# Value projection moved ahead of the query/key projection, start-up transposes of x interleaved with its first weight unit, the first two weight splits shared between Pool and Vector, and the down-projection K tiles regrouped

A Trainium2 kernel in raw Bass, reviewed for correctness before it was run.

## The reference

~~~python
import math
import jax, jax.numpy as jnp
from jax import lax
import numpy as np
D_MODEL = 1024
BATCH = 1
SEQ = 512
DEPTH = 1
HEAD_DIM = 64
FOX_HEADS = 4
DIFF_HEADS = 4
DIL_HEADS = 8
FOX_W = FOX_HEADS * HEAD_DIM
DIFF_W = DIFF_HEADS * HEAD_DIM
DIL_W = DIL_HEADS * HEAD_DIM
MIX_W = FOX_W + DIFF_W + DIL_W
DIFF_QK_DIM = HEAD_DIM // 2
IN_COLS = 3 * MIX_W + FOX_HEADS
Q_BLOCK = 128
DIL_CONFIGS = ((128, 1), (512, 4), (2048, 16))
MEM_TOKENS = 256
MEM_HEADS = 4
MEM_HEAD_DIM = D_MODEL // MEM_HEADS
D_FF = 2816
CONV_WIDTH = 3
ALPHA = (2 * DEPTH) ** 0.25
BETA = (8 * DEPTH) ** -0.25
LN_EPS = 1e-5
NEG_INF = -1e30
FORGET_BIAS_INIT = 3.0
kernel_name = 'hybrid_fox_diff_dilated_postnorm_decoder'
def layer_norm(x, g, b):
    xf = x.astype(jnp.float32)
    mu = jnp.mean(xf, axis=-1, keepdims=True)
    var = jnp.mean(jnp.square(xf - mu), axis=-1, keepdims=True)
    y = (xf - mu) * lax.rsqrt(var + LN_EPS) * g.astype(jnp.float32) + b.astype(jnp.float32)
    return y.astype(x.dtype)
def rms_norm(x, g):
    xf = x.astype(jnp.float32)
    return xf * lax.rsqrt(jnp.mean(jnp.square(xf), axis=-1, keepdims=True) + LN_EPS) * g.astype(jnp.float32)
def alibi_slopes():
    n = DIFF_HEADS + DIL_HEADS
    slopes = 2.0 ** (-8.0 * np.arange(1, n + 1) / n)
    stride = n // DIFF_HEADS
    diff_sel = np.arange(0, n, stride)[:DIFF_HEADS]
    dil_sel = np.setdiff1d(np.arange(n), diff_sel)
    return (jnp.asarray(slopes[diff_sel], dtype=jnp.float32),
            jnp.asarray(slopes[dil_sel], dtype=jnp.float32))
def fox_attention(q, k, v, f_logit, b_f):
    B, S, H, Dh = q.shape
    log_f = jax.nn.log_sigmoid(f_logit.astype(jnp.float32) + b_f.astype(jnp.float32))
    c = jnp.cumsum(log_f, axis=1).transpose(0, 2, 1)
    kpos = jnp.arange(S)
    scale = Dh ** -0.5
    def block(i):
        start = i * Q_BLOCK
        qb = lax.dynamic_slice_in_dim(q, start, Q_BLOCK, axis=1)
        cb = lax.dynamic_slice_in_dim(c, start, Q_BLOCK, axis=2)
        s = jnp.einsum('bqhd,bkhd->bhqk', qb, k).astype(jnp.float32) * scale
        qpos = start + jnp.arange(Q_BLOCK)
        causal = kpos[None, :] <= qpos[:, None]
        s = jnp.where(causal, s + cb[..., :, None] - c[..., None, :], NEG_INF)
        p = jax.nn.softmax(s, axis=-1)
        return jnp.einsum('bhqk,bkhd->bqhd', p.astype(v.dtype), v)
    out = lax.map(block, jnp.arange(S // Q_BLOCK))
    return out.transpose(1, 0, 2, 3, 4).reshape(B, S, H, Dh)
def diff_attention(q, k, v, slopes, lam, norm_g, lam_init):
    B, S, H, Dh = v.shape
    kpos = jnp.arange(S)
    scale = DIFF_QK_DIM ** -0.5
    def block(i):
        start = i * Q_BLOCK
        qb = lax.dynamic_slice_in_dim(q, start, Q_BLOCK, axis=1)
        s = jnp.einsum('bqhcd,bkhcd->bhcqk', qb, k).astype(jnp.float32) * scale
        qpos = start + jnp.arange(Q_BLOCK)
        dist = qpos[:, None] - kpos[None, :]
        alibi = -slopes[:, None, None, None] * dist
        s = jnp.where(dist >= 0, s + alibi, NEG_INF)
        p = jax.nn.softmax(s, axis=-1)
        w = p[:, :, 0] - lam * p[:, :, 1]
        return jnp.einsum('bhqk,bkhd->bqhd', w.astype(v.dtype), v)
    out = lax.map(block, jnp.arange(S // Q_BLOCK))
    out = out.transpose(1, 0, 2, 3, 4).reshape(B, S, H, Dh)
    return (rms_norm(out, norm_g) * (1.0 - lam_init)).astype(v.dtype)
def strided_window_attention(q, k, v, slopes, window, dil):
    B, S, H, Dh = q.shape
    n_back = window // dil
    L = -(-S // dil)
    L = -(-L // Q_BLOCK) * Q_BLOCK
    Sp = L * dil
    nb = L // Q_BLOCK
    def strided(a):
        a = jnp.pad(a, ((0, 0), (0, Sp - S), (0, 0), (0, 0)))
        return a.reshape(B, L, dil, H, Dh).transpose(0, 2, 1, 3, 4).reshape(B, dil, nb, Q_BLOCK, H, Dh)
    def with_prev(a):
        prev = jnp.pad(a, ((0, 0), (0, 0), (1, 0), (0, 0), (0, 0), (0, 0)))[:, :, :-1]
        return jnp.concatenate([prev, a], axis=3)
    qs = strided(q)
    kb = with_prev(strided(k))
    vb = with_prev(strided(v))
    s = jnp.einsum('brnqhd,brnkhd->brnhqk', qs, kb).astype(jnp.float32) * (Dh ** -0.5)
    qi = jnp.arange(Q_BLOCK)
    ki = jnp.arange(2 * Q_BLOCK) - Q_BLOCK
    delta = qi[:, None] - ki[None, :]
    key_pos = jnp.arange(nb)[:, None] * Q_BLOCK + ki[None, :]
    valid = ((delta >= 0) & (delta <= n_back))[None] & (key_pos >= 0)[:, None, :]
    alibi = -slopes[:, None, None] * (dil * delta)
    s = jnp.where(valid[:, None], s + alibi, NEG_INF)
    m = jnp.max(s, axis=-1, keepdims=True)
    e = jnp.exp(s - m)
    den = jnp.sum(e, axis=-1, keepdims=True)
    o = jnp.einsum('brnhqk,brnkhd->brnqhd', (e / den).astype(v.dtype), vb)
    lse = (m + jnp.log(den))[..., 0]
    o = o.reshape(B, dil, L, H, Dh).transpose(0, 2, 1, 3, 4).reshape(B, Sp, H, Dh)[:, :S]
    lse = lse.transpose(0, 1, 2, 4, 3).reshape(B, dil, L, H).transpose(0, 2, 1, 3).reshape(B, Sp, H)[:, :S]
    return o, lse
def dilated_mixture_attention(q, k, v, slopes):
    outs, lses = [], []
    for window, dil in DIL_CONFIGS:
        o, lse = strided_window_attention(q, k, v, slopes, window, dil)
        outs.append(o)
        lses.append(lse)
    wts = jax.nn.softmax(jnp.stack(lses, 0), axis=0)
    out = jnp.einsum('cbsh,cbshd->bshd', wts, jnp.stack(outs, 0).astype(jnp.float32))
    return out.astype(v.dtype)
def memory_cross_attention(x, mem, w_q, w_kv, w_o):
    B, S, _ = x.shape
    M = mem.shape[1]
    q = (x @ w_q).reshape(B, S, MEM_HEADS, MEM_HEAD_DIM)
    k, v = jnp.split(mem @ w_kv, 2, axis=-1)
    k = k.reshape(B, M, MEM_HEADS, MEM_HEAD_DIM)
    v = v.reshape(B, M, MEM_HEADS, MEM_HEAD_DIM)
    s = jnp.einsum('bqhd,bkhd->bhqk', q, k).astype(jnp.float32) * (MEM_HEAD_DIM ** -0.5)
    p = jax.nn.softmax(s, axis=-1)
    o = jnp.einsum('bhqk,bkhd->bqhd', p.astype(v.dtype), v).reshape(B, S, D_MODEL)
    return o @ w_o
def conv_glu_ffn(x, w_up, conv_w, conv_b, w_down):
    u = x @ w_up
    u = lax.conv_general_dilated(u, conv_w, window_strides=(1,), padding=((CONV_WIDTH - 1, 0),),
                                 dimension_numbers=('NWC', 'WIO', 'NWC'),
                                 feature_group_count=2 * D_FF) + conv_b
    g, val = jnp.split(u, 2, axis=-1)
    return (jax.nn.gelu(g) * val) @ w_down
def setup_inputs(seed: int = 0) -> dict:
    key = jax.random.key(seed)
    ks = jax.random.split(key, 24)
    f32 = jnp.float32
    nrm = lambda k, shape, scale: jax.random.normal(k, shape, f32) * scale
    gain = lambda k, shape: 1.0 + 0.02 * jax.random.normal(k, shape, f32)
    return {
        'x': jax.random.normal(ks[0], (BATCH, SEQ, D_MODEL), f32),
        'mem': jax.random.normal(ks[1], (BATCH, MEM_TOKENS, D_MODEL), f32),
        'w_in': nrm(ks[2], (DEPTH, D_MODEL, IN_COLS), D_MODEL ** -0.5),
        'b_f': FORGET_BIAS_INIT + nrm(ks[3], (DEPTH, FOX_HEADS), 0.1),
        'lambda_q1': nrm(ks[4], (DEPTH, DIFF_QK_DIM), 0.1),
        'lambda_k1': nrm(ks[5], (DEPTH, DIFF_QK_DIM), 0.1),
        'lambda_q2': nrm(ks[6], (DEPTH, DIFF_QK_DIM), 0.1),
        'lambda_k2': nrm(ks[7], (DEPTH, DIFF_QK_DIM), 0.1),
        'diff_norm_g': gain(ks[8], (DEPTH, HEAD_DIM)),
        'w_o': nrm(ks[9], (DEPTH, MIX_W, D_MODEL), MIX_W ** -0.5 * BETA),
        'ln1_g': gain(ks[10], (DEPTH, D_MODEL)),
        'ln1_b': nrm(ks[11], (DEPTH, D_MODEL), 0.02),
        'w_mq': nrm(ks[12], (DEPTH, D_MODEL, D_MODEL), D_MODEL ** -0.5),
        'w_mkv': nrm(ks[13], (DEPTH, D_MODEL, 2 * D_MODEL), D_MODEL ** -0.5),
        'w_mo': nrm(ks[14], (DEPTH, D_MODEL, D_MODEL), D_MODEL ** -0.5 * BETA),
        'ln2_g': gain(ks[15], (DEPTH, D_MODEL)),
        'ln2_b': nrm(ks[16], (DEPTH, D_MODEL), 0.02),
        'w_up': nrm(ks[17], (DEPTH, D_MODEL, 2 * D_FF), D_MODEL ** -0.5),
        'conv_w': nrm(ks[18], (DEPTH, CONV_WIDTH, 1, 2 * D_FF), CONV_WIDTH ** -0.5),
        'conv_b': nrm(ks[19], (DEPTH, 2 * D_FF), 0.02),
        'w_down': nrm(ks[20], (DEPTH, D_FF, D_MODEL), D_FF ** -0.5 * BETA),
        'ln3_g': gain(ks[21], (DEPTH, D_MODEL)),
        'ln3_b': nrm(ks[22], (DEPTH, D_MODEL), 0.02),
    }
def reference(x, mem, w_in, b_f, lambda_q1, lambda_k1, lambda_q2, lambda_k2, diff_norm_g, w_o,
              ln1_g, ln1_b, w_mq, w_mkv, w_mo, ln2_g, ln2_b, w_up, conv_w, conv_b, w_down,
              ln3_g, ln3_b):
    B, S, _ = x.shape
    diff_slopes, dil_slopes = alibi_slopes()
    widths = [FOX_W, FOX_W, FOX_W, FOX_HEADS, DIFF_W, DIFF_W, DIFF_W, DIL_W, DIL_W, DIL_W]
    split_points = [int(p) for p in np.cumsum(widths)[:-1]]
    for l in range(DEPTH):
        h = x @ w_in[l]
        fq, fk, fv, ff, dq, dk, dv, cq, ck, cv = jnp.split(h, split_points, axis=-1)
        heads = lambda a, n: a.reshape(B, S, n, HEAD_DIM)
        fox_out = fox_attention(heads(fq, FOX_HEADS), heads(fk, FOX_HEADS), heads(fv, FOX_HEADS), ff, b_f[l])
        lam_init = 0.8 - 0.6 * math.exp(-0.3 * l)
        lam = (jnp.exp(jnp.sum(lambda_q1[l].astype(jnp.float32) * lambda_k1[l].astype(jnp.float32)))
               - jnp.exp(jnp.sum(lambda_q2[l].astype(jnp.float32) * lambda_k2[l].astype(jnp.float32)))
               + lam_init)
        diff_out = diff_attention(dq.reshape(B, S, DIFF_HEADS, 2, DIFF_QK_DIM),
                                  dk.reshape(B, S, DIFF_HEADS, 2, DIFF_QK_DIM),
                                  heads(dv, DIFF_HEADS), diff_slopes, lam, diff_norm_g[l], lam_init)
        dil_out = dilated_mixture_attention(heads(cq, DIL_HEADS), heads(ck, DIL_HEADS), heads(cv, DIL_HEADS), dil_slopes)
        mix = jnp.concatenate([fox_out, diff_out, dil_out], axis=2).reshape(B, S, MIX_W) @ w_o[l]
        x = layer_norm(ALPHA * x + mix, ln1_g[l], ln1_b[l])
        x = layer_norm(ALPHA * x + memory_cross_attention(x, mem, w_mq[l], w_mkv[l], w_mo[l]), ln2_g[l], ln2_b[l])
        x = layer_norm(ALPHA * x + conv_glu_ffn(x, w_up[l], conv_w[l], conv_b[l], w_down[l]), ln3_g[l], ln3_b[l])
    return x
_drawn_inputs = setup_inputs
def setup_inputs(seed=0):
    import zlib
    import numpy as np
    out = dict(_drawn_inputs(seed))
    spreads = {}
    factors = {'b_f': 64.0,
     'lambda_q1': 5.396,
     'lambda_k1': 6.806,
     'lambda_q2': 8.0,
     'lambda_k2': 8.0,
     'diff_norm_g': 23.374,
     'ln1_g': 2.785,
     'ln1_b': 2.704,
     'ln2_g': 2.726,
     'ln2_b': 2.734,
     'conv_b': 6.616,
     'ln3_g': 7.534,
     'ln3_b': 7.754}
    for name, (base, spread) in spreads.items():
        noise = np.random.default_rng([zlib.crc32(name.encode()), seed]).standard_normal(out[name].shape)
        drawn = base * np.exp(spread * noise) if base else spread * noise
        out[name] = __import__('jax').numpy.asarray(drawn.astype(out[name].dtype))
    for name, factor in factors.items():
        out[name] = (out[name] * factor).astype(out[name].dtype)
    return out
~~~

## The kernel before

This version passed the check below.

Parts that the change does not touch are left out, as marked.

~~~python
from contextlib import ExitStack
import numpy as np
import concourse.bass as bass
from concourse import mybir
F32 = mybir.dt.float32
F32R = mybir.dt.float32r
I32 = mybir.dt.int32
ALU = mybir.AluOpType
ACT = mybir.ActivationFunctionType
AX = mybir.AxisListType
P = 128
SEQ = 512
D = 1024
MEM = 256
HD = 64
FOX, DIFF, DIL = 4, 4, 8
FOX_W, DIFF_W, DIL_W = FOX * HD, DIFF * HD, DIL * HD
HEADS = FOX + DIFF + DIL
D_FF = 2816
MEM_HEADS = 4
TT = SEQ // P
KT = D // P
MT = MEM // P
FT = D_FF // P
UNIT = 2048
HALF = 512
ALPHA = 2.0 ** 0.25
LN_EPS = 1e-5
NEG = -1e30
BIG = 3e38
LAM_INIT = 0.2
N_SLOPES = DIFF + DIL
SLOPES = [float(np.float32(2.0 ** (-8.0 * j / N_SLOPES))) for j in range(1, N_SLOPES + 1)]
DIFF_SLOPES = SLOPES[::N_SLOPES // DIFF]
DIL_SLOPES = [s for j, s in enumerate(SLOPES) if j % (N_SLOPES // DIFF)]
PHASES = [("qk", "fm", 8, 2), ("v", "tm", 4, 4), ("mv", "tm", 4, 2), ("wo", "tm", 4, 4),
          ("mk", "tm", 4, 2), ("mq", "fm", 4, 2), ("mo", "tm", 4, 4), ("up", "fm", 2 * FT // 2, 2),
          ("down", "tm", 12, 4)]
UNIT0, CHUNK0, CHUNKS = {}, {}, {}
_u = _c = 0
for _name, _kind, _n, _ch in PHASES:
    UNIT0[_name], CHUNK0[_name], CHUNKS[_name] = _u, _c, _ch
    _u, _c = _u + _n, _c + _n * _ch
N_UNITS = _u
DOWN_KT = [2, 4, 4, 4, 4, 4]
DOWN_K0 = [0, 2, 6, 10, 14, 18]
def chunks_through(phase, n):
    return CHUNK0[phase] + CHUNKS[phase] * n
HEAD_ORDER = [FOX + h for h in range(DIFF)] + list(range(FOX)) + list(range(FOX + DIFF, HEADS))
STEPS = [(hp, i) for hp in range(HEADS) for i in range(TT)]
N_STEPS = len(STEPS)
def is_diff(hp):
    return hp < DIFF
def is_fox(hp):
    return DIFF <= hp < DIFF + FOX
def maps_of(s):
    return [2 * s, 2 * s + 1] if is_diff(STEPS[s][0]) else [DIFF * TT + s]
N_MAPS = maps_of(N_STEPS - 1)[-1] + 1
# ... lines 59 to 65 left out
N_ITEMS = bias_item(N_STEPS - 1) + 1
LAST_MAP_OF_ITEM = [max(maps_of(s)[-1] for s in range(N_STEPS) if bias_item(s) == n) for n in range(N_ITEMS)]
HEAD_BLOCKS = TT * (TT + 1) // 2
# ... lines 69 to 74 left out
FILL = 3
FILL_STARTS = [2, 11, 40, 49]
FILL_STEPS = 3 * KT // FILL
AHEAD = 2
PAIR_LAG = 10
TURN_OF_STEP, TURN_OF_PAIR = {}, {}
# ... lines 81 to 84 left out
STEP_OF_TURN = {t: s for s, t in TURN_OF_STEP.items()}
PAIR_OF_TURN = {t: p for p, t in TURN_OF_PAIR.items()}
S_BANKS = [4, 5, 0]
FILL_BANK = 1
T_BANKS = [6, 7]
O_BANKS = [2, 3]
X_S_BANKS = [4, 5, 2, 3]
X_AHEAD = 2
# ... lines 93 to 102 left out
def build_layer(nc, x, mem, w_in, b_f, lq1, lk1, lq2, lk2, diff_g, w_o, ln1_g, ln1_b, w_mq, w_mkv,
# ... lines 104 to 107 left out
    def sb(name, shape, dt=F32, stack=ctx):
        return stack.enter_context(nc.sbuf_tensor(name, shape, dt))
    def sem(name):
        return ctx.enter_context(nc.semaphore(name))
    with ctx:
# ... lines 113 to 164 left out
        ps = ctx.enter_context(nc.psum_tensor("ps", [P, 8, HALF], F32))
# ... lines 166 to 176 left out
        gate_w_loaded = sem("gate_w_loaded")
        rows_loaded = sem("rows_loaded")
        lam_loaded = sem("lam_loaded")
        raw_loaded = [sem(f"raw_loaded{s}") for s in range(2)]
        gains_loaded = [sem(f"gains_loaded{n}") for n in range(3)]
        stored = sem("stored")
        ident_made = sem("ident_made")
        masks_zeroed = sem("masks_zeroed")
        masks_made = sem("masks_made")
        ones_made = sem("ones_made")
        hi_split = sem("hi_split")
        split_done = sem("split_done")
        bias_scaled = sem("bias_scaled")
        bias_made = sem("bias_made")
        dense_done = sem("dense_done")
        x_turned = sem("x_turned")
        x_hi_done = sem("x_hi_done")
        x_lo_done = sem("x_lo_done")
        ff_summed = sem("ff_summed")
        gate_chain = sem("gate_chain")
        gate_exp = sem("gate_exp")
        forget_turned = sem("forget_turned")
        forget_q_ready = sem("forget_q_ready")
        forget_spread = sem("forget_spread")
        forget_k_ready = sem("forget_k_ready")
# ... lines 202 to 262 left out
        act_step = sem("act_step")
        def fm_src(w, c0, n):
            return w[0].rearrange("(k p) c -> p k c", p=P)[:, :, bass.ds(c0, n)]
        def tm_src(w, k0, nk, c0, n):
            return w[0].rearrange("(k p) c -> p k c", p=P)[:, k0:k0 + nk, bass.ds(c0, n)]
        def fm_slot(t, s):
            return t[:, s, :].rearrange("p (k c) -> p k c", k=KT)
        def tm_slot(t, s, nk=4):
            return t[:, s, 0:nk * HALF].rearrange("p (k c) -> p k c", k=nk)
        doubled = [UNIT0["v"], UNIT0["v"] + 1]
        def loaded_value(u):
            return 16 * (u // 2 + 1 + sum(1 for d in doubled if d % 2 == u % 2 and d <= u))
        FQ, FK, FV, FF = 0, FOX_W, 2 * FOX_W, 3 * FOX_W
        DQ = FF + FOX
        DK, DV = DQ + DIFF_W, DQ + 2 * DIFF_W
        CQ = DQ + 3 * DIFF_W
        CK, CV = CQ + DIL_W, CQ + 2 * DIL_W
        block = ctx.enter_context(nc.Block())
        @block.sync
        def _(sp):
            def load(u, dst, src, last_wait=None):
                if u >= 2:
                    sp.wait_ge(split_done, u - 1)
                sp.dma_start(dst, src).then_inc(raw_loaded[u % 2], 16)
            def load_tm_halves(phase, w, c0):
                for h in range(2):
                    for k in range(2):
                        load(UNIT0[phase] + 2 * h + k, tm_slot(raw, k), tm_src(w, 4 * k, 4, c0 + HALF * h, HALF))
            sp.dma_start(x_tok[:, 0, :], x[0, 0:P, :]).then_inc(x_loaded[0], 16)
            for t in range(1, TT):
                sp.dma_start(x_tok[:, t, :], x[0, t * P:(t + 1) * P, :]).then_inc(x_loaded[t], 16)
            for n, c in enumerate([FQ, FK, DQ, DK, CQ, CK, CQ + 256, CK + 256]):
                load(n, fm_slot(raw, n % 2), fm_src(w_in, c, 256))
            for k in range(2):
                load(UNIT0["v"] + k, tm_slot(raw, k)[:, :, 0:FOX_W], tm_src(w_in, 4 * k, 4, FV, FOX_W))
                sp.dma_start(tm_slot(raw, k)[:, :, FOX_W:HALF],
                             tm_src(w_in, 4 * k, 4, DV, DIFF_W)).then_inc(raw_loaded[k], 16)
            for k in range(2):
                load(UNIT0["v"] + 2 + k, tm_slot(raw, k), tm_src(w_in, 4 * k, 4, CV, HALF))
            load_tm_halves("mv", w_mkv, D)
            load_tm_halves("wo", w_o, 0)
            sp.wait_ge(scored, N_MAPS)
            sp.dma_start(side_gain[:, 0, :], ln1_g.to_broadcast([P, D])).then_inc(gains_loaded[0], 16)
            sp.dma_start(side_gain[:, 1, :], ln1_b.to_broadcast([P, D])).then_inc(gains_loaded[0], 16)
            load_tm_halves("mk", w_mkv, 0)
            for n in range(4):
                load(UNIT0["mq"] + n, fm_slot(raw, n % 2), fm_src(w_mq, 256 * n, 256))
            sp.wait_ge(ln_applied[0], TT)
            sp.dma_start(side_gain[:, 0, :], ln2_g.to_broadcast([P, D])).then_inc(gains_loaded[1], 16)
            sp.dma_start(side_gain[:, 1, :], ln2_b.to_broadcast([P, D])).then_inc(gains_loaded[1], 16)
            load_tm_halves("mo", w_mo, 0)
            u0 = UNIT0["up"]
            with sp.Fori(0, FT // 2) as t:
                for s in range(2):
                    sp.wait_ge(split_done, 2 * t + (u0 + s - 1))
                    sp.dma_start(fm_slot(raw, s), fm_src(w_up, 256 * t + s * D_FF, 256)).then_inc(raw_loaded[s], 16)
            u0 = UNIT0["down"]
            with sp.Fori(0, 2) as h:
                for n in range(6):
                    sp.wait_ge(split_done, 6 * h + (u0 + n - 1))
                    sp.dma_start(tm_slot(raw, n % 2, DOWN_KT[n]),
                                 tm_src(w_down, DOWN_K0[n], DOWN_KT[n], HALF * h, HALF)).then_inc(raw_loaded[n % 2], 16)
            sp.wait_ge(gate_lo_done, 2 + FT)
            sp.dma_start(side_gain[:, 0, :], ln3_g.to_broadcast([P, D])).then_inc(gains_loaded[2], 16)
            sp.dma_start(side_gain[:, 1, :], ln3_b.to_broadcast([P, D])).then_inc(gains_loaded[2], 16)
            for t in range(TT):
                sp.wait_ge(ln_applied[2], t + 1)
                sp.dma_start(out[0, t * P:(t + 1) * P, :], x_tok[:, t, :]).then_inc(stored, 16)
            sp.wait_ge(stored, 16 * TT)
        @block.gpsimd
        def _(pool):
            pool.memset(ident[:, :], 0.0).then_inc(masks_zeroed, 1)
            pool.memset(causal[:, :], 0.0).then_inc(masks_zeroed, 1)
            pool.memset(prob_t[0:FOX, 0, :], 0.0).then_inc(masks_zeroed, 1)
            pool.wait_ge(masks_zeroed, 3)
            pool.affine_select(out=ident[:, :], in_=ident[:, :], compare_op=ALU.not_equal, fill=1.0, base=0,
                               pattern=[[-1, P]], channel_multiplier=1).then_inc(ident_made, 1)
            pool.iota(dist[:, :], [[-1, SEQ]], base=SEQ - P, channel_multiplier=1,
                      allow_small_or_imprecise_dtypes=True).then_inc(masks_made, 1)
            pool.affine_select(out=causal[:, :], in_=causal[:, :], compare_op=ALU.is_ge, fill=NEG, base=SEQ - P,
                               pattern=[[-1, SEQ]], channel_multiplier=1).then_inc(masks_made, 1)
            pool.affine_select(out=fsel, in_=fsel, compare_op=ALU.not_equal, fill=1.0, base=0,
                               pattern=[[-1, FOX], [0, P]], channel_multiplier=1).then_inc(masks_made, 1)
            pool.iota(prob_rows[:, 3, :].bitcast(I32), [[-1, SEQ]], base=SEQ - P,
                      channel_multiplier=1).then_inc(masks_made, 1)
            def split(u, s, free_chunks, n=UNIT):
                pool.wait_ge(raw_loaded[s], loaded_value(u))
                if free_chunks is not None:
                    pool.wait_ge(dense_done, free_chunks)
                pool.tensor_scalar(w_hi[:, s, 0:n], raw[:, s, 0:n], 1.0, 0.0, ALU.mult, ALU.add).then_inc(hi_split, 1)
                pool.wait_ge(hi_split, u + 1)
                pool.tensor_tensor(w_lo[:, s, 0:n], raw[:, s, 0:n], w_hi[:, s, 0:n].bitcast(F32),
                                   ALU.subtract).then_inc(split_done, 1)
            chunks_to = [0] * (N_UNITS + 1)
            for name, _, n, ch in PHASES:
                for j in range(n):
                    chunks_to[UNIT0[name] + j + 1] = chunks_to[UNIT0[name] + j] + ch
            def split_units(first, last):
                for u in range(first, last):
                    split(u, u % 2, chunks_to[u - 1] if u >= 2 else None)
            split_units(0, UNIT0["mv"] + 2)
            def make_bias(n):
                slot = side[:, n % 4, :]
                if n == 0:
# ... lines 367 to 370 left out
                if DIFF <= n < DIFF + FOX * TT:
# ... lines 372 to 376 left out
                    pool.tensor_scalar(slot[:, 0:w], causal[:, SEQ - w:SEQ], forget_q[:, i, h:h + 1], 1.0,
                                       ALU.add, ALU.mult).then_inc(bias_scaled, 1)
                    pool.wait_ge(bias_scaled, n + 1)
                    pool.tensor_tensor(slot[:, 0:w], slot[:, 0:w], scratch[:, h, 0:w],
# ... lines 381 to 385 left out
                else:
                    slope, mask = DIL_SLOPES[n - DIFF - FOX * TT], dil_mask
                    pool.wait_ge(dil_mask_made, 1)
                pool.tensor_scalar(slot, dist[:, :], -slope, 1.0, ALU.mult, ALU.mult).then_inc(bias_scaled, 1)
                pool.wait_ge(bias_scaled, n + 1)
                pool.tensor_tensor(slot, slot, mask[:, :], ALU.add).then_inc(bias_made, 1)
            for n in range(N_ITEMS):
                make_bias(n)
# ... lines 394 to 400 left out
            with pool.Fori(0, FT // 2) as t:
                for s in range(2):
                    u = u0 + s
                    pool.wait_ge(raw_loaded[s], 16 * t + loaded_value(u))
                    pool.wait_ge(dense_done, 4 * t + (chunks_to[u0] + 2 * (s - 1)))
                    pool.reg_add(rounded, rounded, 1)
                    pool.tensor_scalar(w_hi[:, s, :], raw[:, s, :], 1.0, 0.0, ALU.mult, ALU.add).then_inc(hi_split, 1)
                    pool.wait_ge(hi_split, rounded)
                    pool.tensor_tensor(w_lo[:, s, :], raw[:, s, :], w_hi[:, s, :].bitcast(F32),
                                       ALU.subtract).then_inc(split_done, 1)
            u0 = UNIT0["down"]
            with pool.Fori(0, 2) as h:
                for n in range(6):
                    u, s, w = u0 + n, n % 2, DOWN_KT[n] * HALF
                    pool.wait_ge(raw_loaded[s], 48 * h + loaded_value(u))
                    pool.wait_ge(dense_done, chunks_to[u - 1])
                    pool.wait_ge(dense_done, 24 * h + (chunks_to[u0] + 4 * (n - 1)))
                    pool.reg_add(rounded, rounded, 1)
                    pool.tensor_scalar(w_hi[:, s, 0:w], raw[:, s, 0:w], 1.0, 0.0, ALU.mult,
                                       ALU.add).then_inc(hi_split, 1)
                    pool.wait_ge(hi_split, rounded)
                    pool.tensor_tensor(w_lo[:, s, 0:w], raw[:, s, 0:w], w_hi[:, s, 0:w].bitcast(F32),
                                       ALU.subtract).then_inc(split_done, 1)
        @block.tensor
        def _(pe):
            def fm_unit(s, done_value, bank, bank_free, operand_ready=None):
                pe.wait_ge(split_done, done_value)
                for q in range(2):
                    bank_free(q)
                    for k in range(KT):
                        if operand_ready and q == 0:
                            operand_ready(k)
                        for n, (w, a) in enumerate([(w_hi, act_hi), (w_hi, act_lo), (w_lo, act_hi)]):
                            mm = pe.matmul(ps[:, bank + q, :], fm_slot(w, s)[:, k, q * P:(q + 1) * P],
                                           a[:, k, :], start=(k == 0 and n == 0),
                                           stop=(k == KT - 1 and n == 2))
                    mm.then_inc(dense_done, 1)
            def tm_unit(s, done_value, a_hi, a_lo, k0, nk, first, last, bank_free, tiles, bank=0):
                pe.wait_ge(split_done, done_value)
                for t in range(tiles):
                    if first:
                        bank_free(t)
                    for k in range(nk):
                        for n, (w, a) in enumerate([(w_hi, a_hi), (w_hi, a_lo), (w_lo, a_hi)]):
                            out_bank = ps[:, bass.ds(bank + t, 1), :].rearrange("p a b -> p (a b)")
                            mm = pe.matmul(out_bank, a[:, k0 + k, t * P:(t + 1) * P], tm_slot(w, s, nk)[:, k, :],
                                           start=(first and k == 0 and n == 0),
                                           stop=(last and k == nk - 1 and n == 2))
                    mm.then_inc(dense_done, 1)
            def tm_phase(phase, evac, a_hi=act_hi, a_lo=act_lo, tiles=TT, before_last_tile=lambda: None):
                pe.sem_inc(evac, tiles)
                with pe.Fori(0, 2) as h:
                    for k in range(2):
# ... lines 454 to 457 left out
                        tm_unit(k, 2 * h + (UNIT0[phase] + k + 1), a_hi, a_lo, 4 * k, 4, k == 0, k == 1,
                                bank_free, tiles)
            def fm_phase(phase, evac, pairs, operand_ready=None):
                pe.sem_inc(evac, 4)
                def pair(t, ready=None):
                    for s in range(2):
                        fm_unit(s, 2 * t + (UNIT0[phase] + s + 1), 2 * s,
                                lambda q, s=s: pe.wait_ge(evac, 4 * t + (2 * s + q + 1)),
                                ready if s == 0 else None)
                if operand_ready:
                    pair(0, operand_ready)
                with pe.Fori(1 if operand_ready else 0, pairs) as t:
                    pair(t)
            pe.wait_ge(ident_made, 1)
            for n in range(2 * TT):
                t, g = n // 2, n % 2
                if g == 0:
                    pe.wait_ge(x_loaded[t], 16)
                if n >= 4:
                    pe.wait_ge(x_lo_done, n - 3)
                for k in range(4):
                    mm = pe.transpose(ps[:, 4 + n % 4, k * P:(k + 1) * P],
                                      x_tok[:, t, (4 * g + k) * P:(4 * g + k + 1) * P], ident[:, :])
                mm.then_inc(x_turned, 1)
            pe.wait_ge(x_lo_done, 2 * TT)
            pe.wait_ge(gate_chain, 2)
            for k in range(KT):
                for n, (w, a) in enumerate([(wff_hi, act_hi), (wff_hi, act_lo), (wff_lo, act_hi)]):
                    mm = pe.matmul(ps[0:FOX, 4, :], w[:, k, :], a[:, k, :], start=(k == 0 and n == 0),
                                   stop=(k == KT - 1 and n == 2))
            mm.then_inc(ff_summed, 1)
            fm_phase("qk", qk_evac, 4)
            pe.wait_ge(gate_chain, 6)
            for i in range(TT):
                mm = pe.transpose(ps[:, 5, i * FOX:(i + 1) * FOX], fg[:, 2, i * P:(i + 1) * P],
                                  ident[0:FOX, 0:FOX])
            mm.then_inc(forget_turned, 1)
            pe.wait_ge(rows_loaded, 16 * 8)
            for r in range(8):
                n = 2 * FT if r < 4 else KT
                mm = pe.transpose(ps[:, 6, r * 2 * FT:r * 2 * FT + n], side_rows[0:n, r, :], ident[0:n, 0:n])
            mm.then_inc(rows_turned, 1)
            pe.wait_ge(qk_evac, 4 + 16)
            tm_phase("v", v_evac)
            for n in range(2 * MT):
                t, g = n // 2, n % 2
                if g == 0:
                    pe.wait_ge(mem_loaded[t], 16)
                if n < 2:
                    pe.wait_ge(forget_q_ready, 1)
                    pe.wait_ge(cols_ready, 2)
                for k in range(4):
                    mm = pe.transpose(ps[:, 4 + n, k * P:(k + 1) * P],
                                      mem_tok[:, t, (4 * g + k) * P:(4 * g + k + 1) * P], ident[:, :])
                mm.then_inc(mem_turned, 1)
            pe.wait_ge(masks_made, 3)
            for h in range(FOX):
                pe.wait_ge(mem_lo_done, 2 * MT)
                pe.matmul(ps[:, 4 + h, :], fsel[:, h, :], fg[:, 2, :], start=True, stop=True).then_inc(forget_spread, 1)
            pe.wait_ge(v_evac, 4 + 8)
            def scores(s):
                hp, i = STEPS[s]
                for j, m in enumerate(maps_of(s)):
                    if m < 2:
                        pe.wait_ge(forget_k_ready, FOX)
                    if m >= len(S_BANKS):
                        pe.wait_ge(scored, m - len(S_BANKS) + 1)
                    tq, tk, r, d = qk_place(hp, j)
                    pe.matmul(ps[:, S_BANKS[m % len(S_BANKS)], 0:(i + 1) * P], qk_t[r:r + d, tq, i * P:(i + 1) * P],
                              qk_t[r:r + d, tk, 0:(i + 1) * P], start=True, stop=True).then_inc(qk_done, 1)
            def turn_bank_free(turn):
                last = turn - 2
# ... lines 530 to 533 left out
            def turn_probs(s):
# ... lines 535 to 539 left out
                for b in range(i + 1):
                    mm = pe.transpose(ps[:, T_BANKS[turn % 2], b * P:(b + 1) * P],
                                      prob[:, c + b * P:c + (b + 1) * P], ident[:, :])
                mm.then_inc(turned, 1)
            def weigh_values(s):
                hp, i = STEPS[s]
# ... lines 546 to 550 left out
                for b in range(i + 1):
                    mm = pe.matmul(ps[r:r + HD, O_BANKS[hp // 2 % 2], i * P:(i + 1) * P],
                                   v_tok[:, b, head * HD:(head + 1) * HD], prob_t[:, s % 2, b * P:(b + 1) * P],
                                   start=(b == 0), stop=(b == i))
                mm.then_inc(pv_done, 1)
            def sum_squares(p):
                turn = TURN_OF_PAIR[p]
# ... lines 558 to 560 left out
                pe.matmul(ps[:, T_BANKS[turn % 2], :], head_ones[:, :], rms_t(p), start=True,
                          stop=True).then_inc(rms_summed, 1)
            def fill(k):
                for n, first in enumerate(FILL_STARTS):
# ... lines 565 to 567 left out
                    if k == first:
                        pe.wait_ge(split_done, UNIT0["mv"] + 2 * h + 2)
                        if n >= 1:
                            pe.wait_ge(mv_evac, n)
# ... lines 572 to 575 left out
                    if k == first + FILL_STEPS - 1:
                        mm.then_inc(mv_half, 1) if t == 0 else mm.then_inc(dense_done, 2 * CHUNKS["mv"])
            for s in range(AHEAD + 1):
                scores(s)
# ... lines 580 to 589 left out
            def turn_z(n, k):
                if k >= 4:
                    pe.wait_ge([y_by_act, y_by_vec][k % 2][n], k // 2 - 1)
                for t in range(TT):
                    mm = pe.transpose(ps[:, 4 + k % 4, t * P:(t + 1) * P], x_tok[:, t, k * P:(k + 1) * P],
                                      ident[:, :])
                mm.then_inc(z_turned[n], 1)
            def normed_ready(n, k):
                if 1 <= k < KT - 3:
# ... lines 599 to 620 left out
            def x_scores(c):
# ... lines 622 to 627 left out
                for f in range(2):
                    mm = pe.matmul(ps[:, X_S_BANKS[c % 4], 0:MEM], xq_t[:, 2 * h + f, i * P:(i + 1) * P],
                                   mem_kt[:, 2 * h + f, :], start=(f == 0), stop=(f == 1))
                mm.then_inc(xs_done, 1)
            def x_turn(c):
                if c % 2 == 0 and c >= 4:
                    pe.wait_ge(xp_t_ready, c // 2 - 1)
                pe.wait_ge(x_scaled, c + 1)
                for m in range(MT):
                    mm = pe.transpose(ps[:, 6 + (c // 2) % 2, ((c % 2) * MT + m) * P:((c % 2) * MT + m + 1) * P],
                                      xp[:, c % 4, m * P:(m + 1) * P], ident[:, :])
                mm.then_inc(xp_turned, 1)
            def x_weigh(h):
                pe.wait_ge(xp_t_ready, 2 * h + 2)
                for f in range(2):
                    if h >= 1:
                        pe.wait_ge(xo_lo_done, 2 * (h - 1) + f + 1)
                    for m in range(MT):
                        c = (2 * h + f) * P
                        mm = pe.matmul(ps[:, f, :], mem_v[:, m, c:c + P], xp_t[:, h % 2, m, :],
                                       start=(m == 0), stop=(m == MT - 1))
                    mm.then_inc(xo_done, 1)
            N_X = MEM_HEADS * TT
            for c in range(X_AHEAD + 1):
# ... lines 652 to 666 left out
            with pe.Fori(0, 2) as h:
                for n in range(6):
                    pe.wait_ge(gate_lo_done, 2 + DOWN_K0[n] + DOWN_KT[n])
                    tm_unit(n % 2, 6 * h + (UNIT0["down"] + n + 1), gate_hi, gate_lo, DOWN_K0[n], DOWN_KT[n],
                            n == 0, n == 5, lambda t: pe.wait_ge(conv_done, 2 * FT * h + (t + 1)), TT,
                            4 - 4 * h)
        @block.scalar
        def _(act):
            steps = [0]
            def chain(ins):
                steps[0] += 1
                ins.then_inc(act_step, 1)
                act.wait_ge(act_step, steps[0])
            act.dma_start(wff[:, :, :], fm_src(w_in, FF, FOX)).then_inc(gate_w_loaded, 16)
            act.dma_start(bf_col[:, :], b_f.rearrange("a h -> h a")).then_inc(gate_w_loaded, 16)
            for r in range(3):
# ... lines 683 to 694 left out
            for n in range(2 * TT):
                t, g = n // 2, n % 2
                act.wait_ge(x_turned, n + 1)
                act.activation(act_hi[:, 4 * g:4 * g + 4, t * P:(t + 1) * P],
                               ps[:, 4 + n % 4, :].rearrange("p (k t) -> p k t", k=4), ACT.Copy).then_inc(x_hi_done, 1)
            act.wait_ge(count_ready, 1)
            act.activation(dil_mask[:, :], prob_rows[:, 0, :], ACT.Ln).then_inc(count_ln, 1)
            act.wait_ge(lam_summed, 2)
            act.activation(lam_s[:, 2:4], lam_s[:, 0:2], ACT.Exp).then_inc(lam_exp, 1)
            act.wait_ge(gate_chain, 4)
            act.activation(fg[:, 2, :], fg[:, 1, :], ACT.Exp, scale=-1.0).then_inc(gate_exp, 1)
            act.wait_ge(gate_exp, 1)
            act.activation(fg[:, 1, :], fg[:, 2, :], ACT.Ln, bias=1.0).then_inc(gate_exp, 1)
            for n in range(16):
                act.wait_ge(dense_done, n + 1)
                scale = 1.0
                if n % 4 < 2:
                    scale = float(np.float32((HD // 2) ** -0.5)) if 4 <= n < 8 else HD ** -0.5
                act.activation(qk_t[:, n, :], ps[:, n % 4, :], ACT.Copy, scale=scale).then_inc(qk_evac, 1)
            act.wait_ge(rows_turned, 1)
            act.activation(conv_cols[:, :, :], ps[:, 6, 0:8 * FT].rearrange("p (r f) -> p r f", r=4), ACT.Copy)\
               .then_inc(cols_ready, 1)
            act.activation(ln_cols[:, :, :], ps[:, 6, 8 * FT:16 * FT].rearrange("p (r f) -> p r f", r=4)[:, :, 0:KT],
                           ACT.Copy).then_inc(cols_ready, 1)
            for n in range(2 * TT):
                h, t = n // TT, n % TT
                act.wait_ge(dense_done, chunks_through("v", 2 * h + 1) + t + 1)
                act.activation(v_tok[:, t, HALF * h:HALF * (h + 1)], ps[:, t, :], ACT.Copy).then_inc(v_evac, 1)
            for n in range(2 * MT):
                t, g = n // 2, n % 2
                act.wait_ge(mem_turned, n + 1)
                act.activation(mem_hi[:, 4 * g:4 * g + 4, t * P:(t + 1) * P],
                               ps[:, 4 + n, :].rearrange("p (k t) -> p k t", k=4), ACT.Copy).then_inc(mem_hi_done, 1)
            for h in range(FOX):
                act.wait_ge(forget_spread, h + 1)
                act.activation(scratch[:, h, :], ps[:, 4 + h, :], ACT.Copy).then_inc(forget_k_ready, 1)
            def exps(s):
                hp, i = STEPS[s]
                for j, m in enumerate(maps_of(s)):
                    act.wait_ge(scored, m + 1)
# ... lines 735 to 738 left out
            def keep_probs(s):
# ... lines 740 to 744 left out
                w = (i + 1) * P
                act.activation(prob_t[:, s % 2, 0:w], ps[:, T_BANKS[turn % 2], 0:w], ACT.Copy).then_inc(prob_t_ready, 1)
            def square(p):
                act.wait_ge(pv_done, 8 * (p + 1))
# ... lines 749 to 756 left out
            def output_high(p):
# ... lines 758 to 760 left out
                else:
                    act.wait_ge(pv_done, 8 * (p + 1))
                    src = ps[:, O_BANKS[p % 2], :]
                act.activation(act_hi[:, HEAD_ORDER[2 * p] // 2, :], src, ACT.Copy).then_inc(o_hi_done, 1)
            for s in range(AHEAD):
                exps(s)
            for k in range(N_STEPS + 1):
# ... lines 768 to 771 left out
                if k - FILL_STEPS + 1 in FILL_STARTS:
# ... lines 773 to 776 left out
                    else:
                        act.wait_ge(dense_done, chunks_through("mv", 2 * h + 2))
                    act.activation(mem_v[:, t, HALF * h:HALF * (h + 1)], ps[:, FILL_BANK, :], ACT.Copy)\
                       .then_inc(mv_evac, 1)
# ... lines 781 to 822 left out
            N_X = MEM_HEADS * TT
# ... lines 824 to 839 left out
            def xo_high(h):
                for f in range(2):
                    act.wait_ge(xo_done, 2 * h + f + 1)
                    act.activation(act_hi[:, 2 * h + f, :], ps[:, f, :], ACT.Copy).then_inc(xo_hi_done, 1)
            for c in range(X_AHEAD):
                x_exp(c)
# ... lines 846 to 857 left out
            with act.Fori(0, FT // 2) as t:
                def tap2(q, tile0):
                    act.wait_ge(dense_done, 4 * t + (CHUNK0["up"] + q + 1))
                    if q < 2:
                        act.wait_ge(gelu_done, 2 * t + (q + 1))
# ... lines 863 to 876 left out
                for q in range(2):
                    act.wait_ge(gated, 2 * t + (2 + q + 1))
                    act.wait_ge(cols_ready, 2)
                    act.activation(gate_hi[:, bass.ds(2 * t + q, 1), :].rearrange("p a b -> p (a b)"),
                                   side[:, 2 + q, :], ACT.Copy).then_inc(gate_hi_done, 1)
            ln_rstd(2)
        @block.vector
        def _(vec):
            steps = [0]
            def chain(ins):
                steps[0] += 1
                ins.then_inc(vec_step, 1)
                vec.wait_ge(vec_step, steps[0])
            def sub_hi(dst, src, hi):
                return vec.tensor_tensor(dst, src, hi.bitcast(F32), ALU.subtract)
            vec.memset(head_ones[:, :], 0.0).then_inc(ones_made, 1)
            vec.wait_ge(ones_made, 1)
            for h in range(2):
                vec.memset(head_ones[h * HD:(h + 1) * HD, h * HD:(h + 1) * HD], 1.0).then_inc(ones_made, 1)
            vec.wait_ge(gate_w_loaded, 32)
            vec.tensor_copy(wff_hi[:, :, :], wff[:, :, :]).then_inc(gate_chain, 1)
            vec.wait_ge(gate_chain, 1)
            sub_hi(wff_lo[:, :, :], wff[:, :, :], wff_hi[:, :, :]).then_inc(gate_chain, 1)
            for n in range(2 * TT):
                t, g = n // 2, n % 2
                vec.wait_ge(x_hi_done, n + 1)
                sub_hi(act_lo[:, 4 * g:4 * g + 4, t * P:(t + 1) * P],
                       ps[:, 4 + n % 4, :].rearrange("p (k t) -> p k t", k=4),
                       act_hi[:, 4 * g:4 * g + 4, t * P:(t + 1) * P]).then_inc(x_lo_done, 1)
            masks = [0]
            def mask_chain(ins):
                masks[0] += 1
                ins.then_inc(mask_step, 1)
                vec.wait_ge(mask_step, masks[0])
            count, m4, m16 = prob_rows[:, 0, :], prob_rows[:, 1, :], prob_rows[:, 2, :]
            dist_i = prob_rows[:, 3, :].bitcast(I32)
            vec.wait_ge(masks_made, 4)
            mask_chain(vec.tensor_scalar(m4.bitcast(I32), dist_i, 3, None, ALU.bitwise_and))
            mask_chain(vec.tensor_scalar(m16.bitcast(I32), dist_i, 15, None, ALU.bitwise_and))
            mask_chain(vec.tensor_scalar(dil_mask[:, :], m4.bitcast(I32), 0.0, None, ALU.is_equal))
            mask_chain(vec.scalar_tensor_tensor(count, dist[:, :], float(P), dil_mask[:, :], ALU.is_le, ALU.add))
            mask_chain(vec.scalar_tensor_tensor(m4, m16.bitcast(I32), 0.0, count, ALU.is_equal, ALU.add))
            vec.tensor_scalar(count, m4, 1.0, None, ALU.max).then_inc(count_ready, 1)
            mask_chain(vec.tensor_scalar(m16, m4, 0.0, NEG, ALU.is_equal, ALU.mult))
            vec.wait_ge(count_ln, 1)
            mask_chain(vec.tensor_tensor(dil_mask[:, :], dil_mask[:, :], causal[:, :], ALU.add))
            vec.tensor_tensor(dil_mask[:, :], dil_mask[:, :], m16, ALU.add).then_inc(dil_mask_made, 1)
            vec.wait_ge(lam_loaded, 16 * 6)
            for n in range(2):
                vec.tensor_tensor_reduce(lam_in[:, 2 * n, :], lam_in[:, 2 * n, :], lam_in[:, 2 * n + 1, :], 1.0, 0.0,
                                         ALU.mult, ALU.add, lam_s[:, n:n + 1]).then_inc(lam_summed, 1)
            vec.wait_ge(ff_summed, 1)
            vec.wait_ge(dil_mask_made, 1)
            vec.tensor_scalar(fg[:, 0, :], ps[0:FOX, 4, :], bf_col[:, :], None, ALU.add).then_inc(gate_chain, 1)
            vec.wait_ge(gate_chain, 3)
            vec.scalar_tensor_tensor(fg[:, 1, :], fg[:, 0, :], -1.0, fg[:, 0, :], ALU.mult, ALU.max)\
# ... lines 933 to 969 left out
            def mix(s):
# ... lines 971 to 978 left out
                vec.scalar_tensor_tensor(prob[:, c0:c0 + w], prob[:, c1:c1 + w], mix_s[:, 1, s:s + 1],
                                         prob[:, c0:c0 + w], ALU.mult, ALU.add).then_inc(mixed, 1)
            def norm(s):
                hp, i = STEPS[s]
                c, _ = prob_place(maps_of(s)[0])
                row = prob[:, c:c + (i + 1) * P]
                vec.wait_ge(mixed, s + 1) if is_diff(hp) else vec.wait_ge(exp_done, maps_of(s)[0] + 1)
                chain(vec.reciprocal(den[:, 0, s:s + 1], den[:, 0, s:s + 1]))
                vec.tensor_scalar(row, row, den[:, 0, s:s + 1], None, ALU.mult).then_inc(normed, 1)
# ... lines 988 to 1052 left out
            N_X = MEM_HEADS * TT
# ... lines 1054 to 1114 left out
_INS = ["x", "mem", "w_in", "b_f", "lambda_q1", "lambda_k1", "lambda_q2", "lambda_k2", "diff_norm_g", "w_o",
        "ln1_g", "ln1_b", "w_mq", "w_mkv", "w_mo", "ln2_g", "ln2_b", "w_up", "conv_w", "conv_b", "w_down",
        "ln3_g", "ln3_b"]
_OUTS = [((1, SEQ, D), "float32")]
def kernel(**inputs):
# ... lines 1120 to 1125 left out
    for name in _INS:
        a = _np.ascontiguousarray(inputs[name])
        arrays[f"in_{name}_dram"] = a
        args.append(nc.dram_tensor(f"in_{name}_dram", a.shape, _mybir.dt.from_np(a.dtype), kind="ExternalInput").ap())
    for i, (shape, dtype) in enumerate(_OUTS):
        dt = _mybir.dt.from_np(_np.dtype(dtype))
        args.append(nc.dram_tensor(f"out_{i}_dram", shape, dt, kind="ExternalOutput").ap())
# ... lines 1133 to 1136 left out
~~~

## The change

The change aims to shorten the start of the kernel. The value projection now runs first, and its first unit consumes each 128-token tile of x as soon as that tile has been transposed, while Vector takes half of the high/low split of the first two weight units off Pool. The query/key projection follows, with unit, chunk and evacuation counts renumbered to match. The down projection's K groups become 4, 4, 4, 4, 3, 3 instead of starting with a group of 2.

~~~diff
--- before.py
+++ after.py
@@ -32,19 +32,19 @@
 N_SLOPES = DIFF + DIL
 SLOPES = [float(np.float32(2.0 ** (-8.0 * j / N_SLOPES))) for j in range(1, N_SLOPES + 1)]
 DIFF_SLOPES = SLOPES[::N_SLOPES // DIFF]
 DIL_SLOPES = [s for j, s in enumerate(SLOPES) if j % (N_SLOPES // DIFF)]
-PHASES = [("qk", "fm", 8, 2), ("v", "tm", 4, 4), ("mv", "tm", 4, 2), ("wo", "tm", 4, 4),
+PHASES = [("v", "tm", 4, 4), ("qk", "fm", 8, 2), ("mv", "tm", 4, 2), ("wo", "tm", 4, 4),
           ("mk", "tm", 4, 2), ("mq", "fm", 4, 2), ("mo", "tm", 4, 4), ("up", "fm", 2 * FT // 2, 2),
           ("down", "tm", 12, 4)]
 UNIT0, CHUNK0, CHUNKS = {}, {}, {}
 _u = _c = 0
 for _name, _kind, _n, _ch in PHASES:
     UNIT0[_name], CHUNK0[_name], CHUNKS[_name] = _u, _c, _ch
     _u, _c = _u + _n, _c + _n * _ch
 N_UNITS = _u
-DOWN_KT = [2, 4, 4, 4, 4, 4]
-DOWN_K0 = [0, 2, 6, 10, 14, 18]
+DOWN_KT = [4, 4, 4, 4, 3, 3]
+DOWN_K0 = [0, 4, 8, 12, 16, 19]
 def chunks_through(phase, n):
     return CHUNK0[phase] + CHUNKS[phase] * n
 HEAD_ORDER = [FOX + h for h in range(DIFF)] + list(range(FOX)) + list(range(FOX + DIFF, HEADS))
 STEPS = [(hp, i) for hp in range(HEADS) for i in range(TT)]
@@ -185,8 +185,10 @@
         masks_made = sem("masks_made")
         ones_made = sem("ones_made")
         hi_split = sem("hi_split")
         split_done = sem("split_done")
+        vec_rounded = sem("vec_rounded")
+        vec_split = sem("vec_split")
         bias_scaled = sem("bias_scaled")
         bias_made = sem("bias_made")
         dense_done = sem("dense_done")
         x_turned = sem("x_turned")
@@ -288,18 +290,19 @@
                 for h in range(2):
                     for k in range(2):
                         load(UNIT0[phase] + 2 * h + k, tm_slot(raw, k), tm_src(w, 4 * k, 4, c0 + HALF * h, HALF))
             sp.dma_start(x_tok[:, 0, :], x[0, 0:P, :]).then_inc(x_loaded[0], 16)
-            for t in range(1, TT):
-                sp.dma_start(x_tok[:, t, :], x[0, t * P:(t + 1) * P, :]).then_inc(x_loaded[t], 16)
-            for n, c in enumerate([FQ, FK, DQ, DK, CQ, CK, CQ + 256, CK + 256]):
-                load(n, fm_slot(raw, n % 2), fm_src(w_in, c, 256))
             for k in range(2):
                 load(UNIT0["v"] + k, tm_slot(raw, k)[:, :, 0:FOX_W], tm_src(w_in, 4 * k, 4, FV, FOX_W))
                 sp.dma_start(tm_slot(raw, k)[:, :, FOX_W:HALF],
                              tm_src(w_in, 4 * k, 4, DV, DIFF_W)).then_inc(raw_loaded[k], 16)
+                for t in range(1, TT if k == 0 else 1):
+                    sp.dma_start(x_tok[:, t, :], x[0, t * P:(t + 1) * P, :]).then_inc(x_loaded[t], 16)
             for k in range(2):
+                sp.wait_ge(vec_split, k + 1)
                 load(UNIT0["v"] + 2 + k, tm_slot(raw, k), tm_src(w_in, 4 * k, 4, CV, HALF))
+            for n, c in enumerate([FQ, FK, DQ, DK, CQ, CK, CQ + 256, CK + 256]):
+                load(UNIT0["qk"] + n, fm_slot(raw, n % 2), fm_src(w_in, c, 256))
             load_tm_halves("mv", w_mkv, D)
             load_tm_halves("wo", w_o, 0)
             sp.wait_ge(scored, N_MAPS)
             sp.dma_start(side_gain[:, 0, :], ln1_g.to_broadcast([P, D])).then_inc(gains_loaded[0], 16)
@@ -344,15 +347,16 @@
             pool.affine_select(out=fsel, in_=fsel, compare_op=ALU.not_equal, fill=1.0, base=0,
                                pattern=[[-1, FOX], [0, P]], channel_multiplier=1).then_inc(masks_made, 1)
             pool.iota(prob_rows[:, 3, :].bitcast(I32), [[-1, SEQ]], base=SEQ - P,
                       channel_multiplier=1).then_inc(masks_made, 1)
-            def split(u, s, free_chunks, n=UNIT):
+            def split(u, s, free_chunks):
+                c0 = UNIT // 2 if u < 2 else 0
                 pool.wait_ge(raw_loaded[s], loaded_value(u))
                 if free_chunks is not None:
                     pool.wait_ge(dense_done, free_chunks)
-                pool.tensor_scalar(w_hi[:, s, 0:n], raw[:, s, 0:n], 1.0, 0.0, ALU.mult, ALU.add).then_inc(hi_split, 1)
+                pool.tensor_scalar(w_hi[:, s, c0:], raw[:, s, c0:], 1.0, 0.0, ALU.mult, ALU.add).then_inc(hi_split, 1)
                 pool.wait_ge(hi_split, u + 1)
-                pool.tensor_tensor(w_lo[:, s, 0:n], raw[:, s, 0:n], w_hi[:, s, 0:n].bitcast(F32),
+                pool.tensor_tensor(w_lo[:, s, c0:], raw[:, s, c0:], w_hi[:, s, c0:].bitcast(F32),
                                    ALU.subtract).then_inc(split_done, 1)
             chunks_to = [0] * (N_UNITS + 1)
             for name, _, n, ch in PHASES:
                 for j in range(n):
@@ -467,26 +471,37 @@
                 if operand_ready:
                     pair(0, operand_ready)
                 with pe.Fori(1 if operand_ready else 0, pairs) as t:
                     pair(t)
-            pe.wait_ge(ident_made, 1)
-            for n in range(2 * TT):
-                t, g = n // 2, n % 2
-                if g == 0:
-                    pe.wait_ge(x_loaded[t], 16)
-                if n >= 4:
-                    pe.wait_ge(x_lo_done, n - 3)
-                for k in range(4):
-                    mm = pe.transpose(ps[:, 4 + n % 4, k * P:(k + 1) * P],
-                                      x_tok[:, t, (4 * g + k) * P:(4 * g + k + 1) * P], ident[:, :])
-                mm.then_inc(x_turned, 1)
+            def turn_x(t):
+                pe.wait_ge(x_loaded[t], 16)
+                for n in (2 * t, 2 * t + 1):
+                    if n >= 4:
+                        pe.wait_ge(x_lo_done, n - 3)
+                    for k in range(4):
+                        kt = 4 * (n % 2) + k
+                        mm = pe.transpose(ps[:, 4 + n % 4, k * P:(k + 1) * P], x_tok[:, t, kt * P:(kt + 1) * P],
+                                          ident[:, :])
+                    mm.then_inc(x_turned, 1)
+            turn_x(0)
+            pe.wait_ge(vec_split, 1)
+            def x_tile_ready(t):
+                if t + 1 < TT:
+                    turn_x(t + 1)
+                pe.wait_ge(x_lo_done, 2 * t + 1)
+            tm_unit(0, 1, act_hi, act_lo, 0, 4, True, False, x_tile_ready, TT)
             pe.wait_ge(x_lo_done, 2 * TT)
             pe.wait_ge(gate_chain, 2)
             for k in range(KT):
                 for n, (w, a) in enumerate([(wff_hi, act_hi), (wff_hi, act_lo), (wff_lo, act_hi)]):
                     mm = pe.matmul(ps[0:FOX, 4, :], w[:, k, :], a[:, k, :], start=(k == 0 and n == 0),
                                    stop=(k == KT - 1 and n == 2))
             mm.then_inc(ff_summed, 1)
+            pe.wait_ge(vec_split, 2)
+            tm_unit(1, 2, act_hi, act_lo, 4, 4, False, True, None, TT)
+            for k in range(2):
+                tm_unit(k, 3 + k, act_hi, act_lo, 4 * k, 4, k == 0, k == 1, lambda t: pe.wait_ge(v_evac, t + 1), TT)
+            pe.wait_ge(v_evac, 2 * TT)
             fm_phase("qk", qk_evac, 4)
             pe.wait_ge(gate_chain, 6)
             for i in range(TT):
                 mm = pe.transpose(ps[:, 5, i * FOX:(i + 1) * FOX], fg[:, 2, i * P:(i + 1) * P],
@@ -496,10 +511,8 @@
             for r in range(8):
                 n = 2 * FT if r < 4 else KT
                 mm = pe.transpose(ps[:, 6, r * 2 * FT:r * 2 * FT + n], side_rows[0:n, r, :], ident[0:n, 0:n])
             mm.then_inc(rows_turned, 1)
-            pe.wait_ge(qk_evac, 4 + 16)
-            tm_phase("v", v_evac)
             for n in range(2 * MT):
                 t, g = n // 2, n % 2
                 if g == 0:
                     pe.wait_ge(mem_loaded[t], 16)
@@ -513,9 +526,9 @@
             pe.wait_ge(masks_made, 3)
             for h in range(FOX):
                 pe.wait_ge(mem_lo_done, 2 * MT)
                 pe.matmul(ps[:, 4 + h, :], fsel[:, h, :], fg[:, 2, :], start=True, stop=True).then_inc(forget_spread, 1)
-            pe.wait_ge(v_evac, 4 + 8)
+            pe.wait_ge(qk_evac, 4 + 16)
             def scores(s):
                 hp, i = STEPS[s]
                 for j, m in enumerate(maps_of(s)):
                     if m < 2:
@@ -704,10 +717,14 @@
             act.wait_ge(gate_chain, 4)
             act.activation(fg[:, 2, :], fg[:, 1, :], ACT.Exp, scale=-1.0).then_inc(gate_exp, 1)
             act.wait_ge(gate_exp, 1)
             act.activation(fg[:, 1, :], fg[:, 2, :], ACT.Ln, bias=1.0).then_inc(gate_exp, 1)
+            for n in range(2 * TT):
+                h, t = n // TT, n % TT
+                act.wait_ge(dense_done, chunks_through("v", 2 * h + 1) + t + 1)
+                act.activation(v_tok[:, t, HALF * h:HALF * (h + 1)], ps[:, t, :], ACT.Copy).then_inc(v_evac, 1)
             for n in range(16):
-                act.wait_ge(dense_done, n + 1)
+                act.wait_ge(dense_done, CHUNK0["qk"] + n + 1)
                 scale = 1.0
                 if n % 4 < 2:
                     scale = float(np.float32((HD // 2) ** -0.5)) if 4 <= n < 8 else HD ** -0.5
                 act.activation(qk_t[:, n, :], ps[:, n % 4, :], ACT.Copy, scale=scale).then_inc(qk_evac, 1)
@@ -715,12 +732,8 @@
             act.activation(conv_cols[:, :, :], ps[:, 6, 0:8 * FT].rearrange("p (r f) -> p r f", r=4), ACT.Copy)\
                .then_inc(cols_ready, 1)
             act.activation(ln_cols[:, :, :], ps[:, 6, 8 * FT:16 * FT].rearrange("p (r f) -> p r f", r=4)[:, :, 0:KT],
                            ACT.Copy).then_inc(cols_ready, 1)
-            for n in range(2 * TT):
-                h, t = n // TT, n % TT
-                act.wait_ge(dense_done, chunks_through("v", 2 * h + 1) + t + 1)
-                act.activation(v_tok[:, t, HALF * h:HALF * (h + 1)], ps[:, t, :], ACT.Copy).then_inc(v_evac, 1)
             for n in range(2 * MT):
                 t, g = n // 2, n % 2
                 act.wait_ge(mem_turned, n + 1)
                 act.activation(mem_hi[:, 4 * g:4 * g + 4, t * P:(t + 1) * P],
@@ -896,14 +909,23 @@
             vec.wait_ge(gate_w_loaded, 32)
             vec.tensor_copy(wff_hi[:, :, :], wff[:, :, :]).then_inc(gate_chain, 1)
             vec.wait_ge(gate_chain, 1)
             sub_hi(wff_lo[:, :, :], wff[:, :, :], wff_hi[:, :, :]).then_inc(gate_chain, 1)
+            def split_half(u):
+                hi, lo, src = w_hi[:, u, 0:UNIT // 2], w_lo[:, u, 0:UNIT // 2], raw[:, u, 0:UNIT // 2]
+                vec.wait_ge(raw_loaded[u], loaded_value(u))
+                vec.tensor_copy(hi, src).then_inc(vec_rounded, 1)
+                vec.wait_ge(vec_rounded, u + 1)
+                sub_hi(lo, src, hi).then_inc(vec_split, 1)
             for n in range(2 * TT):
                 t, g = n // 2, n % 2
                 vec.wait_ge(x_hi_done, n + 1)
                 sub_hi(act_lo[:, 4 * g:4 * g + 4, t * P:(t + 1) * P],
                        ps[:, 4 + n % 4, :].rearrange("p (k t) -> p k t", k=4),
                        act_hi[:, 4 * g:4 * g + 4, t * P:(t + 1) * P]).then_inc(x_lo_done, 1)
+                if n == 1:
+                    split_half(0)
+            split_half(1)
             masks = [0]
             def mask_chain(ins):
                 masks[0] += 1
                 ins.then_inc(mask_step, 1)
~~~

## The check

The check is the build for the chip, then a run in the instruction-level simulator with its race detector on. The run must end, and the outputs must be finite and agree with the reference within bounds. The ways it can end:

A. it passes
B. a data race: two accesses to the same memory (SBUF, PSUM or DRAM) that nothing orders, a PSUM bank conflict among them
C. a semaphore race: a wait that different increments can meet, or an increment or clear that is not ordered with a wait and can change what the wait sees
D. deadlock or hang: instructions wait on each other for ever, whether the build finds the cycle, the simulator stops, or the run times out
E. NaN or inf turns up in an output or on the way
F. wrong values: finite, but they differ from the reference by more than the check allows
G. a read of memory that was never written or still holds another tile's data, or an access out of bounds
H. the build refuses the kernel: no space, an operand or instruction that the hardware rules do not allow, or a check of the builder such as low-precision accumulation
I. the chip stops the program with an error

## The review, before the run

**Identity matrix (least trusted).** Pool writes `ident` twice: `pool.memset(ident[:, :], 0.0)`, then the `affine_select` that ends in `.then_inc(ident_made, 1)`. PE reads it in every transpose.

The old PE stream opened with `pe.wait_ge(ident_made, 1)`. The diff deletes that line, and neither `turn_x` nor the code around `turn_x(0)` restores it. PE's first wait is now `pe.wait_ge(x_loaded[t], 16)`. That semaphore is raised by an SP DMA which itself waits for nothing, so it carries no ordering from Pool.

For n = 0 and 1 there is no `x_lo_done` wait either. The first eight transposes therefore read `ident` with no path from Pool's writes. The first PE wait that depends on Pool is `split_done` inside `tm_unit(0, 1, ...)`, which comes after `turn_x(0)`.

In time, the load of x tile 0 (512 KiB, several microseconds) probably lets Pool finish first, so the values may well be right. Order by luck does not satisfy a race detector.

**x pipeline.** `x_tile_ready(t)` turns tile t+1, then waits `x_lo_done >= 2t+1`. Unit 0 needs only K tiles 0..3 of token tile t, which is n = 2t, so the count is exact. The transposes use banks 4..7 and the projection uses banks 0..3. Reuse of banks 4..7 is held by `x_lo_done >= n-3`. Safe.

**Vector/Pool split.** For units 0 and 1, Vector writes columns 0:1024 and Pool writes 1024:2048, so they are disjoint. PE waits for both `split_done` and `vec_split`. `loaded_value(0)` and `loaded_value(1)` are 32, which covers the two DMAs of each. Reloading `raw` for units 2 and 3 waits `vec_split` k+1 and `split_done` 1 or 2. Pool overwrites `w_hi` for unit 2 only after `dense_done >= 4`. Safe.

**Cycle check at start.** Vector reaches `split_half(0)` after n = 1, which needs only `turn_x(0)`. PE then waits `vec_split >= 1`. `split_half(1)` needs raw slot 1, whose loads wait for nothing. Scalar's `gate_chain >= 4` needs the gate sum and the masks, and both come before unit 1's wait can block anything they need. No cycle found.

**Counts.** v has units 0..3 and chunks 0..15; qk has units 4..11 and chunks 16..31; mv still starts at unit 12, chunk 32. Evacuation of v waits 5..8 and then 13..16. Evacuation of qk waits 17..32. `v_evac` no longer gets a pre-increment of 4, so it reaches 8, matching `2 * TT`. A hidden wait for 12 would hang, but none is visible.

**PSUM banks.** qk starts after `v_evac >= 8`, so banks 0..3 are free. The gate sum takes bank 4 after `x_lo_done >= 8`. Scores start after `qk_evac >= 20`, which frees bank 0 for `S_BANKS` and bank 1 for the fill. The memory transposes keep their `forget_q_ready` and `cols_ready` waits. Safe.

**Down regrouping.** 4+4+4+4+3+3 = 22 = FT, and the offsets 0, 4, 8, 12, 16, 19 agree. SP, Pool and PE all read the same lists. Every unit still makes four chunks, so the step of 24 per half holds. Safe.

**Numerics and build.** Vector's `tensor_copy` followed by subtract is the same pair already used for `wff`. The open-ended `c0:` slices stay inside UNIT. Safe.

Every other suspicion is closed by a visible wait. The missing order on `ident` is not.

Chances: A 7%, B 84%, C 2%, D 3%, E 1%, F 1%, G 1%, H 1%, I 0%.

Forecast: B

## The result

The version failed with a data race.

~~~text
RaceCondition: Single-core race (core 0)
READ(ident) without proper synchronization with prior op WRITE(ident) which is Pool instruction #9, but this READ is only synchronized with Pool instructions through #4.
Prior Instruction I-228 :  PL TensorScalarAffineSelect out=[dt.float32@ident_set:[[128, 128], [1, 128]]] in=[R[Pool_val_1065353216_229], dt.float32@ident_set:[[128, 128], [1, 128]]] base=0 pattern=[[-1, 128]] channel_multiplier=1 compare_op=AluOpType.not_equal fill_value=nan  update:S[ident_made]++1
Current Instruction I-625 :  PE Matmult wait:S[x_loaded0]>=16 out=[dt.float32@ps_set+2048:[[4096, 128], [1, 128]]] in=[dt.float32@ident_set:[[128, 128], [1, 128]], dt.float32@x_tok_set:[[4096, 128], [1, 128]]] start_tensor_calc=True stop_tensor_calc=True is_transpose=True tile_size=(128, 128) tile_position=(0, 0) 
~~~

## The repair

A later version passed the same check. Against the failing version:

~~~diff
--- before.py
+++ after.py
@@ -476,18 +476,19 @@
                 pe.wait_ge(x_loaded[t], 16)
                 for n in (2 * t, 2 * t + 1):
                     if n >= 4:
                         pe.wait_ge(x_lo_done, n - 3)
                     for k in range(4):
                         kt = 4 * (n % 2) + k
                         mm = pe.transpose(ps[:, 4 + n % 4, k * P:(k + 1) * P], x_tok[:, t, kt * P:(kt + 1) * P],
                                           ident[:, :])
                     mm.then_inc(x_turned, 1)
+            pe.wait_ge(ident_made, 1)
             turn_x(0)
             pe.wait_ge(vec_split, 1)
             def x_tile_ready(t):
                 if t + 1 < TT:
                     turn_x(t + 1)
                 pe.wait_ge(x_lo_done, 2 * t + 1)
             tm_unit(0, 1, act_hi, act_lo, 0, 4, True, False, x_tile_ready, TT)
             pe.wait_ge(x_lo_done, 2 * TT)
             pe.wait_ge(gate_chain, 2)
~~~

## Why

**The lines.** Pool builds `ident` in two steps: `pool.memset(ident[:, :], 0.0)`, then, after `pool.wait_ge(masks_zeroed, 3)`, the `affine_select` that ends in `.then_inc(ident_made, 1)`. PE reads `ident` as an operand of every transpose of x.

Before the change, the loop that turned x was preceded by `pe.wait_ge(ident_made, 1)`. The change replaced that whole region with `turn_x(t)`, a call `turn_x(0)` and the interleaved first value unit. The wait sat in the replaced text and was not written again. Pool still raises `ident_made`; at this place PE no longer waits on it.

**How the message comes about.** The reported read is a PE Matmult with `is_transpose=True` and `wait:S[x_loaded0]>=16`. Its output is `ps_set+2048`. A row of `ps` is 8 × 512 elements, so 2048 = 4 × 512 is column 0 of bank 4. `x_tok_set` has no offset, so the source is t = 0, kt = 0. This is n = 0, k = 0 inside `turn_x(0)`, the first transpose in the changed code.

Its only wait is on `x_loaded[0]`. SP raises that with the first load of x, which waits on nothing from Pool. The prior write is the `TensorScalarAffineSelect` on `ident` that updates `ident_made`. The checker numbers it Pool instruction #9 and finds PE ordered only through #4.

Nothing else in `turn_x(0)` supplies the order. `x_lo_done` is waited on only for `n >= 4`, so the eight transposes of n = 0 and 1 have no such wait. The first shown PE wait on a Pool increment after them is `split_done` inside `tm_unit(0, 1, ...)`, which comes later. The message names one read, so how the tool would judge the later transposes is not shown.

**The repair.** One line is added: `pe.wait_ge(ident_made, 1)` before `turn_x(0)`. `ident_made` is incremented by the instruction that writes the final matrix. That instruction itself runs after the memset, through the wait on `masks_zeroed`. PE executes its waits in order, so one wait ahead of the first transpose covers the later calls of `turn_x` too.

This is a cure and not a silencing of the check: the consumer now waits for its producer's completion. The wait holds PE back if Pool finishes later than the load.

Nothing else changes in the repair. The new phase order, the shared splits through `vec_split`, the renumbered chunk counts, the dropped pre-increment of `v_evac` and the new `DOWN_KT` groups all remain, and the version passes. None of them caused this failure.

**Not settled.** The evidence does not show what Pool instructions #1 to #4 are or how PE came to be ordered with them. It does not show whether the values in the failing version would have been right, because the run ended at the race.

## On a chip

Possibly: the Trainium skill's architecture page says the engines run in parallel and synchronize only through semaphores, so by the code PE could transpose against an `ident` still unwritten or only zeroed, and the x tile of tokens 0 to 127 would come out wrong. The 512 KiB load of that tile probably outlasts Pool's short set-up, so the harm may rarely or never show, but nothing shown measured it on a chip.

## The review in hindsight

The review found the fault and forecast the right letter. The deciding step compared PE's opening before and after: "The diff deletes that line, and neither `turn_x` nor the code around `turn_x(0)` restores it." It then looked for a substitute order and ruled out the candidates one at a time: `x_loaded` carries nothing from Pool, `x_lo_done` is absent for n = 0 and 1, and `split_done` comes too late. The tool named the first of those eight transposes.

It also kept apart two questions, whether the values would probably be right and whether the read is ordered. That kept the weight on B and off F.

Its closed items agree with the repaired run, which passed with all of them unchanged. One sentence is broader than its evidence: "Every other suspicion is closed by a visible wait." Some of the code the counts depend on is left out, as the review itself conceded for a possible hidden wait on `v_evac`. That did not affect the result.

## What to carry to other kernels

When a change moves or rewrites the first block of an engine's program, list every wait in the deleted text and find where each reappears, above all the one-time waits on constants such as an identity matrix. A semaphore that is still incremented but is no longer waited on ahead of a reader is the sign to look for. A wait on a load orders the reader with that load and with whatever the load itself waited for; it says nothing about another engine's set-up work outside that chain, however early that work is likely to finish.
